# A change to a kernel

A Trainium2 kernel in raw Bass. Each change is traced through the code before it is run; then its result is given, and at the end why.

## The inputs

From the reference program:

~~~python
D_MODEL = 2048
BATCH = 1
SEQ = 256
DEPTH = 1
CHUNK = 64
D_MIX = D_MODEL
D_A = D_MIX // 2
D_B = D_MIX // 4
D_C = D_MIX - D_A - D_B
CONV_A = 3
GMLP_BLOCK = 128
HEADS_B = 4
HEAD_DIM_B = D_B // HEADS_B
CONV_C = 31
D_IN = 3 * D_A + 2 * D_B + 2 * D_C
N_EXPERTS = 32
N_GROUPS = 8
EXPERTS_PER_GROUP = N_EXPERTS // N_GROUPS
TOP_K = 2
D_EXPERT = D_MODEL // 4
MOE_BLOCK = 256
LN_EPS = 1e-5
DEEPNORM_ALPHA = (2 * DEPTH) ** 0.25
DEEPNORM_BETA = (8 * DEPTH) ** -0.25
kernel_name = "hybrid_conv_gmlp_conformer_grouped_moe_deepnorm"
_drawn_inputs = setup_inputs
def setup_inputs(seed: int = 0) -> dict:
    key = jax.random.key(seed)
    ks = jax.random.split(key, 24)
    L, D, E, F = DEPTH, D_MODEL, N_EXPERTS, D_EXPERT
    nrm = lambda k, shape, scale: jax.random.normal(k, shape, jnp.float32) * scale
    return {
        "x": nrm(ks[0], (BATCH, SEQ, D), 1.0),
        "ln_in_g": 1.0 + nrm(ks[1], (D,), 0.02),
        "ln_in_b": nrm(ks[2], (D,), 0.02),
        "w_in": nrm(ks[3], (L, D, D_IN), D ** -0.5),
        "conv_a": nrm(ks[4], (L, CONV_A, D_A), CONV_A ** -0.5),
        "gate_ws": nrm(ks[5], (L, HEADS_B, GMLP_BLOCK, GMLP_BLOCK), GMLP_BLOCK ** -0.5),
        "gate_bs": 1.0 + nrm(ks[6], (L, HEADS_B, GMLP_BLOCK), 0.1),
        "ln_v_g": 1.0 + nrm(ks[7], (L, D_B), 0.02),
        "ln_v_b": nrm(ks[8], (L, D_B), 0.02),
        "conv_c": nrm(ks[9], (L, CONV_C, D_C), CONV_C ** -0.5),
        "conv_c_b": nrm(ks[10], (L, D_C), 0.02),
        "ln_c_g": 1.0 + nrm(ks[11], (L, D_C), 0.02),
        "ln_c_b": nrm(ks[12], (L, D_C), 0.02),
        "w_out": nrm(ks[13], (L, D_MIX, D), DEEPNORM_BETA * D_MIX ** -0.5),
        "ln1_g": 1.0 + nrm(ks[14], (L, D), 0.02),
        "ln1_b": nrm(ks[15], (L, D), 0.02),
        "w_router": nrm(ks[16], (D, E), D ** -0.5),
        "b_router": nrm(ks[17], (E,), 0.01),
        "w1": nrm(ks[18], (L, E, D, F), D ** -0.5),
        "w3": nrm(ks[19], (L, E, D, F), D ** -0.5),
        "w2": nrm(ks[20], (L, E, F, D), DEEPNORM_BETA * F ** -0.5),
        "ln2_g": 1.0 + nrm(ks[21], (L, D), 0.02),
        "ln2_b": nrm(ks[22], (L, D), 0.02),
    }
def setup_inputs(seed=0):
    import zlib
    import numpy as np
    out = dict(_drawn_inputs(seed))
    spreads = {}
    factors = {'ln_v_g': 8.0,
     'ln_v_b': 14.447,
     'conv_c_b': 3.38,
     'ln_c_g': 13.762,
     'ln_c_b': 8.0,
     'ln2_g': 7.641,
     'ln2_b': 7.818}
    for name, (base, spread) in spreads.items():
        noise = np.random.default_rng([zlib.crc32(name.encode()), seed]).standard_normal(out[name].shape)
        drawn = base * np.exp(spread * noise) if base else spread * noise
        out[name] = __import__('jax').numpy.asarray(drawn.astype(out[name].dtype))
    for name, factor in factors.items():
        out[name] = (out[name] * factor).astype(out[name].dtype)
    return out
~~~

## The kernel

This version passes the check below. Parts that the changes do not touch are left out, as marked.

~~~python
from contextlib import ExitStack
import concourse.bass as bass
from concourse import mybir
P = 128
F32 = mybir.dt.float32
I32 = mybir.dt.int32
ALU = mybir.AluOpType
ACT = mybir.ActivationFunctionType
AX_X = mybir.AxisListType.X
EPS = 1e-5
ALPHA = 2.0 ** 0.25
FAR = 1e30
def hybrid_layer(nc, x, ln_in_g, ln_in_b, w_in, conv_a, gate_ws, gate_bs, ln_v_g, ln_v_b,
                 conv_c, conv_c_b, ln_c_g, ln_c_b, w_out, ln1_g, ln1_b, w_router, b_router,
                 w1, w3, w2, ln2_g, ln2_b, out):
    _, SEQ, D = x.shape
    TT = SEQ // P
    KT = D // P
    TAPS_A, D_A = conv_a.shape[1:]
    TAPS_C, D_C = conv_c.shape[1:]
    HEADS = gate_ws.shape[1]
    BLK = gate_ws.shape[2]
    D_B = ln_v_g.shape[1]
    E = w_router.shape[1]
    FE = w1.shape[3]
    FT = FE // P
    CW = 512
    CT = CW // P
    NG, GE = 8, 4
    CAP = 64
    BLOCKS = SEQ // CAP
    PAIRS = E // 2
    NC = D // CW
    N_IN = w_in.shape[2] // CW
    N_OUT = NC
    N_MIX = N_IN + N_OUT
    STEP_CHUNKS = 6
    RING = 3
    HALF = KT // 2
    ROW_A = TAPS_C + 3
    ROWS = ROW_A + 2 * TAPS_A
    PAD_A, PAD_C = TAPS_A - 1, TAPS_C - 1
# ... lines 43 to 48 left out
    N_FIRST = 4
    assert len(in_cols) == N_IN
    with ExitStack() as ctx:
        def sb(name, shape, dt=F32):
            return ctx.enter_context(nc.sbuf_tensor(name, shape, dt))
        def sem(name):
            return ctx.enter_context(nc.semaphore(name))
        ring = sb("ring", [P, RING, 2, HALF * CW])
        area_a = sb("area_a", [P, TT, D])
        area_b = sb("area_b", [P, TT, D])
        area_c = sb("area_c", [P, KT, SEQ])
        area_d = sb("area_d", [P, KT, SEQ])
        area_g = sb("area_g", [P, 2, D])
        psum = ctx.enter_context(nc.psum_tensor("psum", [P, 8, CW], F32))
        flat_a = area_a[:].rearrange("p t d -> p (t d)")
        flat_g = area_g[:].rearrange("p t d -> p (t d)")
        def quarter(flat, n):
            return flat[:, n * CT * SEQ:(n + 1) * CT * SEQ]
# ... lines 67 to 83 left out
        before = sb("before", [P, P])
        slot_no = sb("slot_no", [P, 2 * TT, CAP])
        group_key = sb("group_key", [P, TT, NG])
        expert_key = sb("expert_key", [P, TT, E])
        w_rt = sb("w_rt", [P, KT, E])
        b_rt = sb("b_rt", [P, E])
        stats = sb("stats", [P, TT, NC, 6])
        mv = sb("mv", [P, TT, 2])
        rstd = sb("rstd", [P, TT, 3])
        v_stats = sb("v_stats", [P, TT, 6])
        c_rstd = sb("c_rstd", [P, 2, SEQ])
        rank = sb("rank", [P, TT, (BLOCKS + 1) * E])
        gate = sb("gate", [P, TT, (BLOCKS + 1) * E])
        one_hot = sb("one_hot", [P, TT, 2, CAP])
        one_hot_g = sb("one_hot_g", [P, TT, 2, CAP])
        one_hot_gt = sb("one_hot_gt", [P, TT, P])
        overflow = sb("overflow", [P, 1], I32)
        flat_d = area_d[:].rearrange("p k s -> p (k s)")
        y_sb = flat_d[:, 0:D]
        silu_h = flat_d[:, D:D + CW]
        hidden = flat_d[:, D + CW:D + 2 * CW]
        hidden_t = flat_d[:, D + 2 * CW:D + 3 * CW].rearrange("p (f s) -> p f s", f=FT)
        rt = flat_d[:, D + 3 * CW:D + 4 * CW].rearrange("p (n w) -> p n w", w=TT * E)
        gathered = area_c[:].rearrange("p k s -> p (k s)")[:, 0:KT * P].rearrange("p (k s) -> p k s", k=KT)
        s_x, s_small, s_ws, s_g, s_vrow, s_out = (
            sem(n) for n in ("x_loaded", "rows_loaded", "ws_loaded", "ln_rows_loaded", "v_rows_loaded", "stored"))
        loaded = [sem(f"chunk_loaded{i}") for i in range(RING)]
        consts = sem("consts_ready")
        chunk_done = sem("chunk_done")
        drained = [sem(f"psum_drained{i}") for i in range(3)]
        extra_ready, extra_drained = sem("extra_ready"), sem("extra_drained")
        dve_step = sem("dve_step")
        var_ready, root_ready = sem("var_ready"), sem("root_ready")
        h0_ready, vn_ready, conv_c_step = sem("h0_ready"), sem("vn_ready"), sem("conv_c_step")
        z_ready, z_used = sem("z_ready"), sem("z_used")
        c_mean, c_sq, c_var, c_varused, c_norm, yc_done = (
            sem(n) for n in ("c_mean_ready", "c_squares_ready", "c_var_ready", "c_var_used", "c_normed", "y_c_done"))
        conv_step = sem("conv_a_step")
        x1_ready, res_ready = sem("x1_ready"), sem("residual_ready")
        logits_ready, probs_ready, picks_ready, ranks_ready = (
            sem(n) for n in ("logits_ready", "probs_ready", "picks_ready", "ranks_ready"))
        flag_ready = sem("flag_ready")
        onehot_ready, gated_ready = sem("onehot_ready"), sem("gated_onehot_ready")
# ... lines 127 to 131 left out
        comb_ready, comb_added = sem("combined_ready"), sem("combined_added")
        y_out = sem("y_out")
        def chunk_psum(n):
            b = 2 * (n % 3)
            return psum[:, b:b + 2, :]
        def channel_psum(n):
            return chunk_psum(n).rearrange("p b (c s) -> p (b c) s", s=SEQ)
        def spread(row):
            return row.partition_broadcast(P)
        block = ctx.enter_context(nc.Block())
        @block.sync
        def _(sp):
            for t in range(TT):
                sp.dma_start(area_a[:, t, :], x[0, t * P:(t + 1) * P, :]).then_inc(s_x, 16)
            def load_mixer_chunk(n):
                if n >= RING:
                    sp.wait_ge(chunk_done, n - RING + 1)
                if n < N_IN:
                    src = w_in[0][:, in_cols[n]:in_cols[n] + CW]
                else:
                    src = w_out[0][:, (n - N_IN) * CW:(n - N_IN + 1) * CW]
                src = src.rearrange("(h k p) c -> h p k c", h=2, p=P)
                for h in range(2):
                    dst = ring[:, n % RING, h, :].rearrange("p (k c) -> p k c", k=HALF)
                    sp.dma_start(dst, src[h]).then_inc(loaded[n % RING], 16)
            for n in range(N_MIX):
                load_mixer_chunk(n)
                if n == N_MIX - 1:
                    sp.dma_start(area_g[:, 0, :], spread(ln1_g[0])).then_inc(s_g, 16)
                    sp.dma_start(area_g[:, 1, :], spread(ln1_b[0])).then_inc(s_g, 16)
            def load_step(it, pair):
                for j in range(STEP_CHUNKS):
                    slot = (N_MIX + j) % RING
                    sp.wait_ge(chunk_done, STEP_CHUNKS * it + N_MIX + j - RING + 1)
                    for i in range(2):
                        e = 2 * pair + i
                        if j < 4:
                            src = (w1, w3)[j // 2][0, e].rearrange("(h k p) f -> h p k f", h=2, p=P)[j % 2]
                            dst = ring[:, slot, i, :].rearrange("p (k f) -> p k f", k=HALF)
                        else:
                            src = w2[0, e].rearrange("(f p) (h d) -> h p f d", p=P, h=2)[j % 2]
                            dst = ring[:, slot, i, :].rearrange("p (f d) -> p f d", f=FT)
                        sp.dma_start(dst, src).then_inc(loaded[slot], 16)
            with sp.Fori(0, PAIRS) as it:
                load_step(it, it)
            sp.wait_ge(x1_ready, TT)
            sp.dma_start(area_g[:, 0, :], spread(ln2_g[0])).then_inc(s_g, 16)
            sp.dma_start(area_g[:, 1, :], spread(ln2_b[0])).then_inc(s_g, 16)
            sp.wait_ge(flag_ready, 1)
            more = sp.value_load(overflow[0:1, 0:1], min_val=0, max_val=1)
            with sp.If(more > 0):
                with sp.Fori(1, BLOCKS) as b:
                    with sp.Fori(0, PAIRS) as p:
                        load_step(b * PAIRS + p, p)
                sp.nop()
            with sp.Else():
                sp.nop()
            for t in range(TT):
                sp.wait_ge(y_out, t + 1)
                sp.dma_start(out[0, t * P:(t + 1) * P, :], area_b[:, t, :]).then_inc(s_out, 16)
            sp.wait_ge(s_out, 16 * TT)
        @block.gpsimd
        def _(pool):
            nc.gpsimd.memset(ones[:], 1.0).then_inc(consts, 1)
            nc.gpsimd.memset(mean_w[:], 1.0 / D_C).then_inc(consts, 1)
            pool.wait_ge(consts, 1)
            nc.gpsimd.affine_select(out=ident[:], in_=ones[:], compare_op=ALU.is_equal, fill=0.0, base=0,
                                    pattern=[[-1, P]], channel_multiplier=1).then_inc(consts, 1)
            nc.gpsimd.affine_select(out=before[:], in_=ones[:], compare_op=ALU.is_gt, fill=0.0, base=0,
                                    pattern=[[1, P]], channel_multiplier=-1).then_inc(consts, 1)
            nc.gpsimd.iota(slot_no[:], pattern=[[0, 2 * TT], [1, CAP]], base=0, channel_multiplier=0,
                           allow_small_or_imprecise_dtypes=True).then_inc(consts, 1)
            nc.gpsimd.iota(group_key[:], pattern=[[0, TT], [-1, NG]], base=NG, channel_multiplier=0,
                           allow_small_or_imprecise_dtypes=True).then_inc(consts, 1)
            nc.gpsimd.iota(expert_key[:], pattern=[[0, TT], [-1, E]], base=E, channel_multiplier=0,
                           allow_small_or_imprecise_dtypes=True).then_inc(consts, 1)
            nc.gpsimd.memset(glu[:, :, 0:PAD_C], 0.0).then_inc(consts, 1)
            nc.gpsimd.memset(gated_x[:, :, 0:PAD_A], 0.0).then_inc(consts, 1)
            pool.wait_ge(consts, 9)
            nc.gpsimd.memset(ws_t[P // 2:P, :, 0:BLK // 2], 0.0).then_inc(consts, 1)
        CONSTS = 10
        @block.tensor
        def _(pe):
            pe.wait_ge(consts, CONSTS)
            pe.wait_ge(s_small, 16 * 6)
            for c in range(CT):
                mm = pe.transpose(psum[:, 6, c * ROWS:(c + 1) * ROWS], rows[:, c * P:(c + 1) * P],
                                  ident[0:ROWS, 0:ROWS])
            mm.then_inc(extra_ready, 1)
            pe.wait_ge(s_ws, 16)
            for h in range(HEADS):
                mm = pe.transpose(psum[:, 7, h * P:(h + 1) * P], ws_raw[:, h, :], ident[:])
            mm.then_inc(extra_ready, 1)
            def turn_rows(ready, t, first):
                pe.wait_ge(ready, t + 1)
                for g in range(KT // 4):
                    n = first + t * (KT // 4) + g
                    pe.wait_ge(extra_drained, n - 1)
                    for j in range(4):
                        k = 4 * g + j
                        mm = pe.transpose(psum[:, 6 + n % 2, j * P:(j + 1) * P],
                                          area_b[:, t, k * P:(k + 1) * P], ident[:])
                    mm.then_inc(extra_ready, 1)
            for t in range(TT):
                turn_rows(h0_ready, t, 2)
            EX = 2 + TT * KT // 4
            pe.wait_ge(extra_drained, EX)
            def weights(n):
                pe.wait_ge(loaded[n % RING], 32 * (n // RING + 1))
                half = [ring[:, n % RING, h, :].rearrange("p (k c) -> p k c", k=HALF) for h in range(2)]
                return lambda k: half[k // HALF][:, k % HALF, :]
            def channels(n, w):
                o = channel_psum(n)
                for c in range(CT):
                    for k in range(KT):
                        mm = pe.matmul(o[:, c, :], w(k)[:, c * P:(c + 1) * P], area_c[:, k, :],
                                       start=k == 0, stop=k == KT - 1)
                mm.then_inc(chunk_done, 1)
            def tokens(n, w, lhs):
                o = chunk_psum(n)
                for t in range(TT):
                    for k in range(KT):
                        mm = pe.matmul(o[:, t, :], lhs[:, k, t * P:(t + 1) * P], w(k),
                                       start=k == 0, stop=k == KT - 1)
                mm.then_inc(chunk_done, 1)
# ... lines 257 to 293 left out
            for t in range(TT):
                turn_rows(x1_ready, t, EX)
            pe.wait_ge(extra_drained, EX + TT * KT // 4)
            for t in range(TT):
                for k in range(KT):
# ... lines 299 to 306 left out
            pe.matmul(psum[:, 1, 2 * E:3 * E], ones[:], picks[:, 0, :], start=True, stop=False)
            pe.matmul(psum[:, 1, 2 * E:3 * E], ones[:], picks[:, 1, :], start=False, stop=True).then_inc(ranks_ready, 1)
            def gather(it):
                pe.wait_ge(onehot_ready, it + 1)
                for g in range(KT // 4):
                    if g >= 2:
# ... lines 313 to 321 left out
            def step(it):
# ... lines 323 to 362 left out
                def combine(c):
                    pe.wait_ge(y_drained, 4 * it + c + 1)
                    if c == 0:
                        pe.wait_ge(gt_drained, it + 1)
                    else:
                        pe.wait_ge(comb_added, 4 * it + c)
                    for t in range(TT):
                        mm = pe.matmul(psum[:, 6 + t, :], one_hot_gt[:, t, :], y_sb[:, c * CW:(c + 1) * CW],
                                       start=True, stop=True)
                        if t == 0 and c % 2 == 0:
                            mm.then_inc(chunk_done, 1)
                    mm.then_inc(comb_ready, 1)
# ... lines 375 to 383 left out
            with pe.Fori(0, PAIRS) as it:
                step(it)
            pe.wait_ge(flag_ready, 1)
            more = pe.value_load(overflow[0:1, 0:1], min_val=0, max_val=1)
            with pe.If(more > 0):
# ... lines 389 to 394 left out
        def _(act):
            act.dma_start(rows[0:TAPS_C, :], conv_c[0]).then_inc(s_small, 16)
            for r, src in enumerate((conv_c_b, ln_c_g, ln_c_b)):
                act.dma_start(rows[TAPS_C + r:TAPS_C + r + 1, :], src).then_inc(s_small, 16)
            for h in range(2):
                act.dma_start(rows[ROW_A + h * TAPS_A:ROW_A + (h + 1) * TAPS_A, :],
                              conv_a[0][:, h * CW:(h + 1) * CW]).then_inc(s_small, 16)
            act.dma_start(ws_raw[:], gate_ws[0].rearrange("h i j -> i h j")).then_inc(s_ws, 16)
            act.dma_start(area_g[:, 0, :], spread(ln_in_g)).then_inc(s_g, 16)
            act.dma_start(area_g[:, 1, :], spread(ln_in_b)).then_inc(s_g, 16)
            act.dma_start(w_rt[:], w_router.rearrange("(k p) e -> p k e", p=P)).then_inc(s_vrow, 16)
            act.dma_start(b_rt[:], spread(b_router)).then_inc(s_vrow, 16)
            act.wait_ge(extra_ready, 1)
            act.activation(chan[:], psum[:, 6, 0:CT * ROWS].rearrange("p (c r) -> p c r", c=CT),
                           ACT.Copy).then_inc(extra_drained, 1)
            act.wait_ge(extra_ready, 2)
            wsp = psum[:, 7, :].rearrange("p (h i) -> p h i", h=HEADS)
            act.activation(ws_t[0:P // 2], wsp[0:P // 2], ACT.Copy)
            act.activation(ws_t[P // 2:P, :, BLK // 2:], wsp[P // 2:P, :, BLK // 2:],
                           ACT.Copy).then_inc(extra_drained, 1)
            def root(n):
                act.wait_ge(var_ready, n)
                act.activation(rstd[:, :, 1], rstd[:, :, 0], ACT.Sqrt).then_inc(root_ready, 1)
            def keep_turned(first):
                for n in range(first, first + TT * KT // 4):
                    t, g = divmod(n - first, KT // 4)
                    act.wait_ge(extra_ready, n + 1)
                    act.activation(area_c[:, 4 * g:4 * g + 4, t * P:(t + 1) * P],
                                   psum[:, 6 + n % 2, :].rearrange("p (j s) -> p j s", j=4),
                                   ACT.Copy).then_inc(extra_drained, 1)
            root(1)
            keep_turned(2)
            act.wait_ge(h0_ready, TT)
            act.dma_start(v_rows[:, 0, :], spread(ln_v_g[0])).then_inc(s_vrow, 16)
            act.dma_start(v_rows[:, 1, :], spread(ln_v_b[0])).then_inc(s_vrow, 16)
            act.dma_start(gate_shift, spread(gate_bs[0])).then_inc(s_vrow, 16)
            act.wait_ge(chunk_done, 1)
            act.activation(plain, channel_psum(0), ACT.Copy).then_inc(drained[0], 1)
            act.wait_ge(chunk_done, 2)
            act.activation(sigm, channel_psum(1), ACT.Sigmoid).then_inc(drained[1], 1)
            root(2)
            act.wait_ge(chunk_done, 4)
            act.activation(u_cm, channel_psum(3), ACT.Copy).then_inc(drained[0], 1)
            act.wait_ge(c_varused, 1)
            act.activation(c_rstd[:, 1, :], c_rstd[:, 0, :], ACT.Sqrt).then_inc(root_ready, 1)
            act.wait_ge(c_norm, 1)
            for c in range(CT):
                act.activation(area_d[:, 12 + c, :], yc[:, c, :], ACT.Silu, scale=chan[:, c, TAPS_C + 1:TAPS_C + 2],
                               bias=chan[:, c, TAPS_C + 2:TAPS_C + 3]).then_inc(yc_done, 1)
            with act.Fori(0, 2) as a:
                act.wait_ge(chunk_done, N_FIRST + 1 + 3 * a)
                act.wait_ge(drained[2], 1 + a)
                act.activation(plain, channel_psum(N_FIRST), ACT.Copy).then_inc(drained[1], 1)
            root(3)
            for t in range(TT):
                act.wait_ge(x1_ready, t + 1)
                act.activation(area_a[:, t, :], area_b[:, t, :], ACT.Copy, scale=ALPHA).then_inc(res_ready, 1)
                first = 2 + TT * KT // 4
                for g in range(KT // 4):
                    n = first + t * (KT // 4) + g
                    act.wait_ge(extra_ready, n + 1)
                    act.activation(area_c[:, 4 * g:4 * g + 4, t * P:(t + 1) * P],
                                   psum[:, 6 + n % 2, :].rearrange("p (j s) -> p j s", j=4),
                                   ACT.Copy).then_inc(extra_drained, 1)
            act.wait_ge(logits_ready, 1)
            act.activation(rt[:, 0, :], psum[:, 0, 0:TT * E], ACT.Sigmoid).then_inc(probs_ready, 1)
            def keep_gathered(it):
                for g in range(KT // 4):
                    act.wait_ge(gather_ready, 4 * it + g + 1)
                    act.activation(gathered[:, 4 * g:4 * g + 4, :],
                                   psum[:, 2 + g % 2, :].rearrange("p (j s) -> p j s", j=4),
                                   ACT.Copy).then_inc(gather_drained, 1)
            def step(it):
                act.wait_ge(chunk_done, STEP_CHUNKS * it + N_MIX + 2)
                act.activation(silu_h, psum[:, 0, :], ACT.Silu).then_inc(silu_ready, 1)
                keep_gathered(it + 1)
                act.wait_ge(ht_ready, it + 1)
                act.activation(hidden_t, psum[:, 2, :].rearrange("p (f s) -> p f s", f=FT),
                               ACT.Copy).then_inc(ht_drained, 1)
                act.wait_ge(gt_ready, it + 1)
                act.activation(one_hot_gt[:], psum[:, 3, 0:TT * P].rearrange("p (t s) -> p t s", t=TT),
                               ACT.Copy).then_inc(gt_drained, 1)
                for c in range(NC):
                    act.wait_ge(y_ready, 4 * it + c + 1)
                    act.activation(y_sb[:, c * CW:(c + 1) * CW], psum[:, 4 + c % 2, :],
                                   ACT.Copy).then_inc(y_drained, 1)
            keep_gathered(0)
            with act.Fori(0, PAIRS) as it:
                step(it)
            act.wait_ge(flag_ready, 1)
            more = act.value_load(overflow[0:1, 0:1], min_val=0, max_val=1)
            with act.If(more > 0):
                with act.Fori(PAIRS, BLOCKS * PAIRS) as it:
                    step(it)
                act.nop()
            with act.Else():
                act.nop()
            root(4)
        @block.vector
        def _(dve):
            v = nc.vector
            steps = [0]
            def link(ins):
                steps[0] += 1
                ins.then_inc(dve_step, 1)
                dve.wait_ge(dve_step, steps[0])
            def inverse_root(n):
                v.tensor_scalar(rstd[:, :, 0], mv[:, :, 1], EPS, None, ALU.add).then_inc(var_ready, 1)
                dve.wait_ge(root_ready, n)
                link(v.reciprocal(rstd[:, :, 2], rstd[:, :, 1]))
            def apply_norm(t, src, ready, scaled_by):
                dst = area_b[:, t, :]
                link(v.tensor_scalar(dst, src, mv[:, t, 0:1], rstd[:, t, 2:3], ALU.subtract, ALU.mult))
                if t == 0:
                    dve.wait_ge(s_g, 32 * scaled_by)
                link(v.tensor_tensor(dst, dst, area_g[:, 0, :], ALU.mult))
                v.tensor_tensor(dst, dst, area_g[:, 1, :], ALU.add).then_inc(ready, 1)
            dve.wait_ge(s_x, 16 * TT)
            for t in range(TT):
                for c in range(NC):
                    link(v.bn_stats(stats[:, t, c, :], area_a[:, t, c * CW:(c + 1) * CW]))
                link(v.bn_aggr(mv[:, t, :], stats[:, t]))
            inverse_root(1)
            for t in range(TT):
                apply_norm(t, area_a[:, t, :], h0_ready, 1)
            dve.wait_ge(drained[0], 1)
            dve.wait_ge(drained[1], 1)
            dve.wait_ge(consts, CONSTS)
            dve.wait_ge(extra_drained, 2)
            link(v.tensor_tensor(glu[:, :, PAD_C:], plain, sigm, ALU.mult))
            for k in range(TAPS_C):
                for c in range(CT):
# ... lines 527 to 540 left out
            for t in range(TT):
                link(v.bn_stats(v_stats[:, t, :], v_ps[:, t, :]))
                link(v.bn_aggr(mv[:, t, :], v_stats[:, t:t + 1, :]))
            inverse_root(2)
            link(v.tensor_scalar(v_tm[:, 0, :], v_ps[:, 0, :], mv[:, 0, 0:1], rstd[:, 0, 2:3],
                                 ALU.subtract, ALU.mult))
            v.tensor_scalar(v_tm[:, 1, :], v_ps[:, 1, :], mv[:, 1, 0:1], rstd[:, 1, 2:3],
                            ALU.subtract, ALU.mult).then_inc(drained[2], 1)
            dve.wait_ge(drained[2], 1)
            dve.wait_ge(s_vrow, 16 * 5)
            link(v.tensor_tensor(v_tm, v_tm, v_rows[:, 0:1, :].to_broadcast([P, TT, CW]), ALU.mult))
            v.tensor_tensor(v_tm, v_tm, v_rows[:, 1:2, :].to_broadcast([P, TT, CW]), ALU.add).then_inc(vn_ready, 1)
            dve.wait_ge(c_mean, 1)
            mean = psum[:, 6:7, 0:SEQ].to_broadcast([P, CT, SEQ])
            link(v.tensor_tensor(yc, yc, mean, ALU.subtract))
            v.tensor_tensor(work, yc, yc, ALU.mult).then_inc(c_sq, 1)
            dve.wait_ge(c_var, 1)
            v.tensor_scalar(c_rstd[:, 0, :], psum[:, 7, 0:SEQ], EPS, None, ALU.add).then_inc(c_varused, 1)
            dve.wait_ge(root_ready, 3)
            link(v.reciprocal(c_rstd[:, 0, :], c_rstd[:, 1, :]))
            v.tensor_tensor(yc, yc, c_rstd[:, 0:1, :].to_broadcast([P, CT, SEQ]), ALU.mult).then_inc(c_norm, 1)
            dve.wait_ge(z_ready, 1)
            z = psum[:, 6:8, :].rearrange("p b (h s) -> p (b h) s", s=SEQ)
            for t in range(TT):
                link(v.tensor_tensor(work[:, :, t * P:(t + 1) * P], z[:, :, t * P:(t + 1) * P], gate_shift, ALU.add))
            dve.wait_ge(drained[0], 2)
            v.tensor_tensor(area_d[:, 8:12, :], work, u_cm, ALU.mult).then_inc(z_used, 1)
            PER = CT * TAPS_A
            with dve.Fori(0, 2) as a:
                dve.wait_ge(chunk_done, N_FIRST + 2 + 3 * a)
                dve.wait_ge(drained[1], 2 + a)
                v.tensor_tensor(gated_x[:, :, PAD_A:], plain, channel_psum(N_FIRST + 1),
                                ALU.mult).then_inc(drained[2], 1)
                dve.wait_ge(drained[2], 2 + a)
                dve.wait_ge(z_used, 1)
# ... lines 576 to 589 left out
                v.tensor_tensor(area_d[:, bass.ds(CT * a, CT), :], work, channel_psum(N_FIRST + 2),
                                ALU.mult).then_inc(drained[0], 1)
            for c in range(N_OUT):
                n = N_IN + c
# ... lines 594 to 602 left out
                for t in range(TT):
                    link(v.bn_stats(stats[:, t, c, :], area_a[:, t, cols]))
            for t in range(TT):
                link(v.bn_aggr(mv[:, t, :], stats[:, t]))
            inverse_root(4)
            for t in range(TT):
                apply_norm(t, area_a[:, t, :], x1_ready, 2)
            def tile(n):
                return rt[:, n, :]
            def t2(ap, w=E):
                return ap.rearrange("p (t e) -> p t e", t=TT)
            probs, sel, val, pick1, pick2, picks, tmp, small = (tile(n) for n in range(8))
            dve.wait_ge(probs_ready, 1)
            link(v.tensor_tensor(t2(sel), t2(probs), b_rt[:].unsqueeze(1).to_broadcast([P, TT, E]), ALU.add))
# ... lines 617 to 628 left out
            best = rstd[:, :, 0]
            def first_largest(dst, scores, key, width, scratch):
                s3 = scores.rearrange("p (t e) -> p t e", t=TT)
                d3 = dst.rearrange("p (t e) -> p t e", t=TT)
                c3 = scratch.rearrange("p (t e) -> p t e", t=TT)
                wide = [P, TT, width]
                link(v.tensor_reduce(best, s3, AX_X, ALU.max))
                link(v.tensor_tensor(c3, s3, best.unsqueeze(2).to_broadcast(wide), ALU.is_equal))
                link(v.tensor_tensor(c3, c3, key, ALU.mult))
                link(v.tensor_reduce(best, c3, AX_X, ALU.max))
                link(v.tensor_tensor(d3, c3, best.unsqueeze(2).to_broadcast(wide), ALU.is_equal))
# ... lines 640 to 643 left out
            link(v.tensor_tensor(v4, s4, q[:, 1, :].unsqueeze(2).to_broadcast(wide), ALU.mult))
            link(v.tensor_tensor(v4, v4, q[:, 3, :].unsqueeze(2).to_broadcast(wide), ALU.add))
            first_largest(pick1, val, expert_key[:], E, tmp)
            link(v.scalar_tensor_tensor(out=val, in0=pick1, scalar=-2 * FAR, in1=val, op0=ALU.mult, op1=ALU.add))
            first_largest(pick2, val, expert_key[:], E, tmp)
            v.tensor_tensor(picks, pick1, pick2, ALU.add).then_inc(picks_ready, 1)
            sums = rstd
            for i, pick in enumerate((pick1, pick2)):
                link(v.tensor_tensor(tmp, pick, probs, ALU.mult))
                link(v.tensor_reduce(sums[:, :, 1 + i], t2(tmp), AX_X, ALU.add))
            link(v.tensor_tensor(best, sums[:, :, 1], sums[:, :, 2], ALU.add))
            link(v.reciprocal(best, best))
            for i, pick in enumerate((pick1, pick2)):
                link(v.tensor_tensor(sums[:, :, 1 + i], sums[:, :, 1 + i], best, ALU.mult))
                link(v.tensor_tensor(t2(pick), t2(pick), sums[:, :, 1 + i].unsqueeze(2).to_broadcast([P, TT, E]),
                                     ALU.mult))
            for b in range(BLOCKS + 1):
                link(v.tensor_tensor(gate[:, :, b * E:(b + 1) * E], t2(pick1), t2(pick2), ALU.add))
            dve.wait_ge(ranks_ready, 1)
            link(v.scalar_tensor_tensor(out=tmp, in0=psum[:, 1, 0:TT * E], scalar=1.0, in1=picks,
                                        op0=ALU.add, op1=ALU.mult))
            for b in range(BLOCKS + 1):
                link(v.tensor_scalar(rank[:, :, b * E:(b + 1) * E], t2(tmp), -1.0 - CAP * b, None, ALU.add))
            link(v.tensor_reduce(best[:, 0:1], psum[:, 1, 2 * E:3 * E], AX_X, ALU.max))
            v.tensor_scalar(overflow[:], best[:, 0:1], float(CAP), None, ALU.is_gt).then_inc(flag_ready, 1)
            def place(it):
                now = rank[:, :, bass.ds(2 * it, 2)].unsqueeze(3).to_broadcast([P, TT, 2, CAP])
                v.tensor_tensor(one_hot[:], slot_no[:].rearrange("p (t i) s -> p t i s", t=TT), now,
                                ALU.is_equal).then_inc(onehot_ready, 1)
            def step(it):
                dve.wait_ge(onehot_ready, it + 1)
                now = gate[:, :, bass.ds(2 * it, 2)].unsqueeze(3).to_broadcast([P, TT, 2, CAP])
                v.tensor_tensor(one_hot_g[:], one_hot[:], now, ALU.mult).then_inc(gated_ready, 1)
                dve.wait_ge(gather_ready, 4 * it + 4)
                dve.wait_ge(gated_ready, it + 1)
                place(it + 1)
                dve.wait_ge(silu_ready, it + 1)
                dve.wait_ge(chunk_done, STEP_CHUNKS * it + N_MIX + 4)
                v.tensor_tensor(hidden, silu_h, psum[:, 1, :], ALU.mult).then_inc(hidden_ready, 1)
                for c in range(NC):
                    dve.wait_ge(comb_ready, 4 * it + c + 1)
                    cols = slice(c * CW, (c + 1) * CW)
                    v.tensor_tensor(area_a[:, 0, cols], area_a[:, 0, cols], psum[:, 6, :], ALU.add)
                    v.tensor_tensor(area_a[:, 1, cols], area_a[:, 1, cols], psum[:, 7, :],
                                    ALU.add).then_inc(comb_added, 1)
            place(0)
            dve.wait_ge(res_ready, TT)
            with dve.Fori(0, PAIRS) as it:
                step(it)
            dve.wait_ge(comb_added, NC * PAIRS)
            more = dve.value_load(overflow[0:1, 0:1], min_val=0, max_val=1)
            with dve.If(more > 0):
                with dve.Fori(PAIRS, BLOCKS * PAIRS) as it:
                    step(it)
                dve.wait_ge(comb_added, NC * PAIRS * BLOCKS)
            with dve.Else():
                dve.nop()
            for t in range(TT):
                for c in range(NC):
                    link(v.bn_stats(stats[:, t, c, :], area_a[:, t, c * CW:(c + 1) * CW]))
                link(v.bn_aggr(mv[:, t, :], stats[:, t]))
            inverse_root(5)
            for t in range(TT):
                apply_norm(t, area_a[:, t, :], y_out, 3)
_INS = ["x", "ln_in_g", "ln_in_b", "w_in", "conv_a", "gate_ws", "gate_bs", "ln_v_g", "ln_v_b", "conv_c",
        "conv_c_b", "ln_c_g", "ln_c_b", "w_out", "ln1_g", "ln1_b", "w_router", "b_router", "w1", "w3", "w2",
        "ln2_g", "ln2_b"]
def kernel(**inputs):
# ... lines 712 to 717 left out
    for name in _INS:
        a = _np.ascontiguousarray(inputs[name])
        arrays[f"in_{name}_dram"] = a
        args.append(nc.dram_tensor(f"in_{name}_dram", a.shape, _mybir.dt.from_np(a.dtype), kind="ExternalInput").ap())
    shape = inputs["x"].shape
    args.append(nc.dram_tensor("out_0_dram", shape, _mybir.dt.float32, kind="ExternalOutput").ap())
# ... lines 724 to 727 left out
~~~

## The check

Each version is built for the chip and then run in the instruction-level simulator with its race detector on. The run must end, and the outputs must be finite and agree with the reference within bounds. A version can fail by a data race, a semaphore race, a deadlock, NaN or inf, wrong values, a read of memory that it has not written, or a refusal by the build. The simulator fills memory that was never written with NaN and refuses most reads of bytes that still belong to an earlier tile.

## Change 1, to the kernel above

~~~diff
--- before.py
+++ after.py
@@ -89,7 +89,7 @@
         b_rt = sb("b_rt", [P, E])
         stats = sb("stats", [P, TT, NC, 6])
         mv = sb("mv", [P, TT, 2])
-        rstd = sb("rstd", [P, TT, 3])
+        rstd = sb("rstd", [P, TT, 4])
         v_stats = sb("v_stats", [P, TT, 6])
         c_rstd = sb("c_rstd", [P, 2, SEQ])
         rank = sb("rank", [P, TT, (BLOCKS + 1) * E])
@@ -105,8 +105,9 @@
         hidden_t = flat_d[:, D + 2 * CW:D + 3 * CW].rearrange("p (f s) -> p f s", f=FT)
         rt = flat_d[:, D + 3 * CW:D + 4 * CW].rearrange("p (n w) -> p n w", w=TT * E)
         gathered = area_c[:].rearrange("p k s -> p (k s)")[:, 0:KT * P].rearrange("p (k s) -> p k s", k=KT)
-        s_x, s_small, s_ws, s_g, s_vrow, s_out = (
-            sem(n) for n in ("x_loaded", "rows_loaded", "ws_loaded", "ln_rows_loaded", "v_rows_loaded", "stored"))
+        s_x = [sem(f"x_loaded{t}") for t in range(TT)]
+        s_small, s_ws, s_g, s_vrow, s_out = (
+            sem(n) for n in ("rows_loaded", "ws_loaded", "ln_rows_loaded", "v_rows_loaded", "stored"))
         loaded = [sem(f"chunk_loaded{i}") for i in range(RING)]
         consts = sem("consts_ready")
         chunk_done = sem("chunk_done")
@@ -114,6 +115,7 @@
         extra_ready, extra_drained = sem("extra_ready"), sem("extra_drained")
         dve_step = sem("dve_step")
         var_ready, root_ready = sem("var_ready"), sem("root_ready")
+        scale_ready, normed, stats_done = sem("norm_scale_ready"), sem("normed"), sem("stats_done")
         h0_ready, vn_ready, conv_c_step = sem("h0_ready"), sem("vn_ready"), sem("conv_c_step")
         z_ready, z_used = sem("z_ready"), sem("z_used")
         c_mean, c_sq, c_var, c_varused, c_norm, yc_done = (
@@ -142,7 +144,7 @@
         @block.sync
         def _(sp):
             for t in range(TT):
-                sp.dma_start(area_a[:, t, :], x[0, t * P:(t + 1) * P, :]).then_inc(s_x, 16)
+                sp.dma_start(area_a[:, t, :], x[0, t * P:(t + 1) * P, :]).then_inc(s_x[t], 16)
             def load_mixer_chunk(n):
                 if n >= RING:
                     sp.wait_ge(chunk_done, n - RING + 1)
@@ -174,7 +176,7 @@
                         sp.dma_start(dst, src).then_inc(loaded[slot], 16)
             with sp.Fori(0, PAIRS) as it:
                 load_step(it, it)
-            sp.wait_ge(x1_ready, TT)
+            sp.wait_ge(x1_ready, 2 * TT)
             sp.dma_start(area_g[:, 0, :], spread(ln2_g[0])).then_inc(s_g, 16)
             sp.dma_start(area_g[:, 1, :], spread(ln2_b[0])).then_inc(s_g, 16)
             sp.wait_ge(flag_ready, 1)
@@ -187,9 +189,11 @@
             with sp.Else():
                 sp.nop()
             for t in range(TT):
-                sp.wait_ge(y_out, t + 1)
-                sp.dma_start(out[0, t * P:(t + 1) * P, :], area_b[:, t, :]).then_inc(s_out, 16)
-            sp.wait_ge(s_out, 16 * TT)
+                for h in range(2):
+                    sp.wait_ge(y_out, 2 * t + h + 1)
+                    cols = slice(h * D // 2, (h + 1) * D // 2)
+                    sp.dma_start(out[0, t * P:(t + 1) * P, cols], area_b[:, t, cols]).then_inc(s_out, 16)
+            sp.wait_ge(s_out, 16 * 2 * TT)
         @block.gpsimd
         def _(pool):
             nc.gpsimd.memset(ones[:], 1.0).then_inc(consts, 1)
@@ -223,8 +227,9 @@
                 mm = pe.transpose(psum[:, 7, h * P:(h + 1) * P], ws_raw[:, h, :], ident[:])
             mm.then_inc(extra_ready, 1)
             def turn_rows(ready, t, first):
-                pe.wait_ge(ready, t + 1)
                 for g in range(KT // 4):
+                    if g % 2 == 0:
+                        pe.wait_ge(ready, 2 * t + g // 2 + 1)
                     n = first + t * (KT // 4) + g
                     pe.wait_ge(extra_drained, n - 1)
                     for j in range(4):
@@ -412,9 +417,16 @@
             act.activation(ws_t[0:P // 2], wsp[0:P // 2], ACT.Copy)
             act.activation(ws_t[P // 2:P, :, BLK // 2:], wsp[P // 2:P, :, BLK // 2:],
                            ACT.Copy).then_inc(extra_drained, 1)
-            def root(n):
+            def root(n, t):
                 act.wait_ge(var_ready, n)
-                act.activation(rstd[:, :, 1], rstd[:, :, 0], ACT.Sqrt).then_inc(root_ready, 1)
+                act.activation(rstd[:, t, 1], rstd[:, t, 0], ACT.Sqrt).then_inc(root_ready, 1)
+            def normalise(n):
+                for t in range(TT):
+                    act.wait_ge(scale_ready, TT * n + t + 1)
+                    for h in range(2):
+                        cols = slice(h * D // 2, (h + 1) * D // 2)
+                        act.activation(area_b[:, t, cols], area_a[:, t, cols], ACT.Identity,
+                                       scale=rstd[:, t, 2:3], bias=rstd[:, t, 3:4]).then_inc(normed, 1)
             def keep_turned(first):
                 for n in range(first, first + TT * KT // 4):
                     t, g = divmod(n - first, KT // 4)
@@ -422,9 +434,11 @@
                     act.activation(area_c[:, 4 * g:4 * g + 4, t * P:(t + 1) * P],
                                    psum[:, 6 + n % 2, :].rearrange("p (j s) -> p j s", j=4),
                                    ACT.Copy).then_inc(extra_drained, 1)
-            root(1)
+            for t in range(TT):
+                root(1 + t, slice(t, t + 1))
+            normalise(0)
             keep_turned(2)
-            act.wait_ge(h0_ready, TT)
+            act.wait_ge(h0_ready, 2 * TT)
             act.dma_start(v_rows[:, 0, :], spread(ln_v_g[0])).then_inc(s_vrow, 16)
             act.dma_start(v_rows[:, 1, :], spread(ln_v_b[0])).then_inc(s_vrow, 16)
             act.dma_start(gate_shift, spread(gate_bs[0])).then_inc(s_vrow, 16)
@@ -432,7 +446,7 @@
             act.activation(plain, channel_psum(0), ACT.Copy).then_inc(drained[0], 1)
             act.wait_ge(chunk_done, 2)
             act.activation(sigm, channel_psum(1), ACT.Sigmoid).then_inc(drained[1], 1)
-            root(2)
+            root(3, slice(0, TT))
             act.wait_ge(chunk_done, 4)
             act.activation(u_cm, channel_psum(3), ACT.Copy).then_inc(drained[0], 1)
             act.wait_ge(c_varused, 1)
@@ -445,19 +459,14 @@
                 act.wait_ge(chunk_done, N_FIRST + 1 + 3 * a)
                 act.wait_ge(drained[2], 1 + a)
                 act.activation(plain, channel_psum(N_FIRST), ACT.Copy).then_inc(drained[1], 1)
-            root(3)
-            for t in range(TT):
-                act.wait_ge(x1_ready, t + 1)
-                act.activation(area_a[:, t, :], area_b[:, t, :], ACT.Copy, scale=ALPHA).then_inc(res_ready, 1)
-                first = 2 + TT * KT // 4
-                for g in range(KT // 4):
-                    n = first + t * (KT // 4) + g
-                    act.wait_ge(extra_ready, n + 1)
-                    act.activation(area_c[:, 4 * g:4 * g + 4, t * P:(t + 1) * P],
-                                   psum[:, 6 + n % 2, :].rearrange("p (j s) -> p j s", j=4),
-                                   ACT.Copy).then_inc(extra_drained, 1)
+            for t in range(TT):
+                root(4 + t, slice(t, t + 1))
+            normalise(1)
+            keep_turned(2 + TT * KT // 4)
             act.wait_ge(logits_ready, 1)
             act.activation(rt[:, 0, :], psum[:, 0, 0:TT * E], ACT.Sigmoid).then_inc(probs_ready, 1)
+            for t in range(TT):
+                act.activation(area_a[:, t, :], area_b[:, t, :], ACT.Copy, scale=ALPHA).then_inc(res_ready, 1)
             def keep_gathered(it):
                 for g in range(KT // 4):
                     act.wait_ge(gather_ready, 4 * it + g + 1)
@@ -489,7 +498,9 @@
                 act.nop()
             with act.Else():
                 act.nop()
-            root(4)
+            for t in range(TT):
+                root(6 + t, slice(t, t + 1))
+            normalise(2)
         @block.vector
         def _(dve):
             v = nc.vector
@@ -498,25 +509,35 @@
                 steps[0] += 1
                 ins.then_inc(dve_step, 1)
                 dve.wait_ge(dve_step, steps[0])
-            def inverse_root(n):
-                v.tensor_scalar(rstd[:, :, 0], mv[:, :, 1], EPS, None, ALU.add).then_inc(var_ready, 1)
+            def variance(t):
+                v.tensor_scalar(rstd[:, t, 0], mv[:, t, 1], EPS, None, ALU.add).then_inc(var_ready, 1)
+            def inverse_root(n, t):
                 dve.wait_ge(root_ready, n)
-                link(v.reciprocal(rstd[:, :, 2], rstd[:, :, 1]))
-            def apply_norm(t, src, ready, scaled_by):
-                dst = area_b[:, t, :]
-                link(v.tensor_scalar(dst, src, mv[:, t, 0:1], rstd[:, t, 2:3], ALU.subtract, ALU.mult))
-                if t == 0:
-                    dve.wait_ge(s_g, 32 * scaled_by)
-                link(v.tensor_tensor(dst, dst, area_g[:, 0, :], ALU.mult))
-                v.tensor_tensor(dst, dst, area_g[:, 1, :], ALU.add).then_inc(ready, 1)
-            dve.wait_ge(s_x, 16 * TT)
-            for t in range(TT):
+                link(v.reciprocal(rstd[:, t, 2], rstd[:, t, 1]))
+            def norm_scale(n, t):
+                one = slice(t, t + 1)
+                inverse_root(n, one)
+                v.scalar_tensor_tensor(out=rstd[:, one, 3], in0=mv[:, one, 0], scalar=-1.0, in1=rstd[:, one, 2],
+                                       op0=ALU.mult, op1=ALU.mult).then_inc(scale_ready, 1)
+            def scale_shift(n, ready):
+                for t in range(TT):
+                    for h in range(2):
+                        cols = slice(h * D // 2, (h + 1) * D // 2)
+                        dst = area_b[:, t, cols]
+                        dve.wait_ge(normed, 2 * TT * n + 2 * t + h + 1)
+                        if t == 0 and h == 0:
+                            dve.wait_ge(s_g, 32 * (n + 1))
+                        link(v.tensor_tensor(dst, dst, area_g[:, 0, cols], ALU.mult))
+                        v.tensor_tensor(dst, dst, area_g[:, 1, cols], ALU.add).then_inc(ready, 1)
+            for t in range(TT):
+                dve.wait_ge(s_x[t], 16)
                 for c in range(NC):
                     link(v.bn_stats(stats[:, t, c, :], area_a[:, t, c * CW:(c + 1) * CW]))
                 link(v.bn_aggr(mv[:, t, :], stats[:, t]))
-            inverse_root(1)
-            for t in range(TT):
-                apply_norm(t, area_a[:, t, :], h0_ready, 1)
+                variance(slice(t, t + 1))
+            for t in range(TT):
+                norm_scale(1 + t, t)
+            scale_shift(0, h0_ready)
             dve.wait_ge(drained[0], 1)
             dve.wait_ge(drained[1], 1)
             dve.wait_ge(consts, CONSTS)
@@ -541,7 +562,8 @@
             for t in range(TT):
                 link(v.bn_stats(v_stats[:, t, :], v_ps[:, t, :]))
                 link(v.bn_aggr(mv[:, t, :], v_stats[:, t:t + 1, :]))
-            inverse_root(2)
+            variance(slice(0, TT))
+            inverse_root(3, slice(0, TT))
             link(v.tensor_scalar(v_tm[:, 0, :], v_ps[:, 0, :], mv[:, 0, 0:1], rstd[:, 0, 2:3],
                                  ALU.subtract, ALU.mult))
             v.tensor_scalar(v_tm[:, 1, :], v_ps[:, 1, :], mv[:, 1, 0:1], rstd[:, 1, 2:3],
@@ -556,7 +578,7 @@
             v.tensor_tensor(work, yc, yc, ALU.mult).then_inc(c_sq, 1)
             dve.wait_ge(c_var, 1)
             v.tensor_scalar(c_rstd[:, 0, :], psum[:, 7, 0:SEQ], EPS, None, ALU.add).then_inc(c_varused, 1)
-            dve.wait_ge(root_ready, 3)
+            dve.wait_ge(root_ready, 4)
             link(v.reciprocal(c_rstd[:, 0, :], c_rstd[:, 1, :]))
             v.tensor_tensor(yc, yc, c_rstd[:, 0:1, :].to_broadcast([P, CT, SEQ]), ALU.mult).then_inc(c_norm, 1)
             dve.wait_ge(z_ready, 1)
@@ -604,9 +626,10 @@
                     link(v.bn_stats(stats[:, t, c, :], area_a[:, t, cols]))
             for t in range(TT):
                 link(v.bn_aggr(mv[:, t, :], stats[:, t]))
-            inverse_root(4)
-            for t in range(TT):
-                apply_norm(t, area_a[:, t, :], x1_ready, 2)
+                variance(slice(t, t + 1))
+            for t in range(TT):
+                norm_scale(5 + t, t)
+            scale_shift(1, x1_ready)
             def tile(n):
                 return rt[:, n, :]
             def t2(ap, w=E):
@@ -647,6 +670,21 @@
             link(v.scalar_tensor_tensor(out=val, in0=pick1, scalar=-2 * FAR, in1=val, op0=ALU.mult, op1=ALU.add))
             first_largest(pick2, val, expert_key[:], E, tmp)
             v.tensor_tensor(picks, pick1, pick2, ALU.add).then_inc(picks_ready, 1)
+            dve.wait_ge(ranks_ready, 1)
+            link(v.scalar_tensor_tensor(out=tmp, in0=psum[:, 1, 0:TT * E], scalar=1.0, in1=picks,
+                                        op0=ALU.add, op1=ALU.mult))
+            def block_ranks(b):
+                link(v.tensor_scalar(rank[:, :, b * E:(b + 1) * E], t2(tmp), -1.0 - CAP * b, None, ALU.add))
+            def place(it):
+                now = rank[:, :, bass.ds(2 * it, 2)].unsqueeze(3).to_broadcast([P, TT, 2, CAP])
+                v.tensor_tensor(one_hot[:], slot_no[:].rearrange("p (t i) s -> p t i s", t=TT), now,
+                                ALU.is_equal).then_inc(onehot_ready, 1)
+            block_ranks(0)
+            place(0)
+            for b in range(1, BLOCKS + 1):
+                block_ranks(b)
+            link(v.tensor_reduce(best[:, 0:1], psum[:, 1, 2 * E:3 * E], AX_X, ALU.max))
+            v.tensor_scalar(overflow[:], best[:, 0:1], float(CAP), None, ALU.is_gt).then_inc(flag_ready, 1)
             sums = rstd
             for i, pick in enumerate((pick1, pick2)):
                 link(v.tensor_tensor(tmp, pick, probs, ALU.mult))
@@ -659,17 +697,6 @@
                                      ALU.mult))
             for b in range(BLOCKS + 1):
                 link(v.tensor_tensor(gate[:, :, b * E:(b + 1) * E], t2(pick1), t2(pick2), ALU.add))
-            dve.wait_ge(ranks_ready, 1)
-            link(v.scalar_tensor_tensor(out=tmp, in0=psum[:, 1, 0:TT * E], scalar=1.0, in1=picks,
-                                        op0=ALU.add, op1=ALU.mult))
-            for b in range(BLOCKS + 1):
-                link(v.tensor_scalar(rank[:, :, b * E:(b + 1) * E], t2(tmp), -1.0 - CAP * b, None, ALU.add))
-            link(v.tensor_reduce(best[:, 0:1], psum[:, 1, 2 * E:3 * E], AX_X, ALU.max))
-            v.tensor_scalar(overflow[:], best[:, 0:1], float(CAP), None, ALU.is_gt).then_inc(flag_ready, 1)
-            def place(it):
-                now = rank[:, :, bass.ds(2 * it, 2)].unsqueeze(3).to_broadcast([P, TT, 2, CAP])
-                v.tensor_tensor(one_hot[:], slot_no[:].rearrange("p (t i) s -> p t i s", t=TT), now,
-                                ALU.is_equal).then_inc(onehot_ready, 1)
             def step(it):
                 dve.wait_ge(onehot_ready, it + 1)
                 now = gate[:, :, bass.ds(2 * it, 2)].unsqueeze(3).to_broadcast([P, TT, 2, CAP])
@@ -686,25 +713,26 @@
                     v.tensor_tensor(area_a[:, 0, cols], area_a[:, 0, cols], psum[:, 6, :], ALU.add)
                     v.tensor_tensor(area_a[:, 1, cols], area_a[:, 1, cols], psum[:, 7, :],
                                     ALU.add).then_inc(comb_added, 1)
-            place(0)
+                    dve.wait_ge(comb_added, 4 * it + c + 1)
+                    v.bn_stats(stats[:, 0, c, :], area_a[:, 0, cols])
+                    v.bn_stats(stats[:, 1, c, :], area_a[:, 1, cols]).then_inc(stats_done, 1)
             dve.wait_ge(res_ready, TT)
             with dve.Fori(0, PAIRS) as it:
                 step(it)
-            dve.wait_ge(comb_added, NC * PAIRS)
+            dve.wait_ge(stats_done, NC * PAIRS)
             more = dve.value_load(overflow[0:1, 0:1], min_val=0, max_val=1)
             with dve.If(more > 0):
                 with dve.Fori(PAIRS, BLOCKS * PAIRS) as it:
                     step(it)
-                dve.wait_ge(comb_added, NC * PAIRS * BLOCKS)
+                dve.wait_ge(stats_done, NC * PAIRS * BLOCKS)
             with dve.Else():
                 dve.nop()
             for t in range(TT):
-                for c in range(NC):
-                    link(v.bn_stats(stats[:, t, c, :], area_a[:, t, c * CW:(c + 1) * CW]))
                 link(v.bn_aggr(mv[:, t, :], stats[:, t]))
-            inverse_root(5)
-            for t in range(TT):
-                apply_norm(t, area_a[:, t, :], y_out, 3)
+                variance(slice(t, t + 1))
+            for t in range(TT):
+                norm_scale(7 + t, t)
+            scale_shift(2, y_out)
 _INS = ["x", "ln_in_g", "ln_in_b", "w_in", "conv_a", "gate_ws", "gate_bs", "ln_v_g", "ln_v_b", "conv_c",
         "conv_c_b", "ln_c_g", "ln_c_b", "w_out", "ln1_g", "ln1_b", "w_router", "b_router", "w1", "w3", "w2",
         "ln2_g", "ln2_b"]
~~~

### Trace

1. The hunks in order.
- `rstd` grows to four columns per tile.
- `s_x` becomes one semaphore per tile.
- New semaphores are `scale_ready`, `normed` and `stats_done`.
- SP waits `x1_ready` at 2*TT and stores the output in four halves.
- `turn_rows` waits per half row.
- ACT's `root(n, t)` works on a slice. The new `normalise` writes `area_b` from `area_a`. The ALPHA copy moves behind the router sigmoid.
- DVE gets `variance`, `norm_scale` and `scale_shift` in place of `apply_norm`.
- `block_ranks`, `place(0)`, the reduction of PSUM bank 1 and `flag_ready` move ahead of the gate arithmetic, with `place(0)` ahead of the reduction.
- `bn_stats` of the result moves into the expert step.

2. `rstd` adds 2*4 = 8 bytes per partition, so the space sum is skipped. With `t` a slice, `rstd[:, t, 0]` and `mv[:, t, 1]` are both [128, 1]. `rstd[:, t, 2:3]` in `normalise` has an integer `t` and is also [128, 1]. Identity with a per-partition scale and bias is the affine form that the Trainium skill's page "ScalarE: Activation LUTs" gives for ACTIVATE. The operands are legal.

3. Do the root counts match?
- `var_ready`: input norm 1, 2; v norm 3; x1 norm 4, 5; last norm 6, 7. ACT calls `root` with 1, 2, 3, 4, 5, 6, 7.
- `root_ready`: 1, 2, 3, then the conv square root makes 4, then 5, 6 and 7, 8. DVE waits 1, 2, then 3, then 4, then `5 + t`, then `7 + t`.

The two sequences agree.

4. Do `scale_ready` and `normed` match? `normalise(0)` waits 1 and 2, `normalise(1)` 3 and 4, `normalise(2)` 5 and 6, and `norm_scale` increments twice per norm. `normed` rises by 4 per norm. For n=1, t=1, h=1 the DVE wait is 4+2+1+1 = 8, the last of that norm. The reciprocal is linked before `scalar_tensor_tensor` reads column 2, and the latter carries the increment, so ACT sees columns 2 and 3 written.

5. Can columns 2 and 3 be overwritten while ACT still reads them? The next writer is the v norm's reciprocal, after `scale_shift(0)` has waited `normed` 4. `sums = rstd` reuses columns 1 and 2 after `scale_shift(1)` has waited `normed` 8. Both are ordered. `best` overwrites column 0 after ACT's square roots, whose `root_ready` 5 and 6 were waited for.

6. Is `area_b` handed over correctly by halves? A half is 1024 columns, eight k tiles, so g = 0, 1 need the first half and g = 2, 3 the second. `turn_rows` waits 2t+1 at g=0 and 2t+2 at g=2; for t=1 these are 3 and 4. ACT runs both `normalise` tiles before `keep_turned(2)`, and DVE needs only `normed`, so no cycle forms. `keep_turned(2 + TT * KT // 4)` covers n = 10..17, as the removed loop did.

7. The removed ACT wait `x1_ready, t + 1` protected the ALPHA copy. Is anything left in its place? ACT has drained n = 17 and passed `logits_ready`; PE reached those only after `x1_ready` 4. So `area_b` is complete and `area_a` may be overwritten. DVE waits `res_ready` before accumulating.

8. Input and output semaphores: each `s_x[t]` has one DMA and a wait of 16. SP waits `y_out` 1, 2, 3, 4 and finally `s_out` 64, the sum of four DMAs. Those close.

9. Statistics in the loop: for it=0, c=0 the wait is `comb_added` 1, which follows both additions, then `bn_stats` reads both tiles. At it=15, c=3 it is 64. After the loop `stats_done` is 16*4 = 64, and 256 on the overflow path. The later `bn_aggr` reads complete statistics.

10. Router data: `block_ranks(0)` is linked, so `place(0)` reads written ranks. `tmp` is overwritten by the gate arithmetic only after all five linked `block_ranks` calls. `picks` is a different tile from `pick1` and `pick2`, so scaling the picks later does not disturb it. `overflow` reads `best` before a later DVE instruction rewrites it, with linked work between.

11. The order around `place(0)`: DVE now runs `block_ranks(0)`, `place(0)`, four more `block_ranks`, and then
`link(v.tensor_reduce(best[:, 0:1], psum[:, 1, 2 * E:3 * E], AX_X, ALU.max))`.
That still reads PSUM bank 1, columns 64 to 95. Formerly `place(0)` came after this read, so `onehot_ready` 1 told PE that bank 1 was finished with. Now `onehot_ready` 1 fires before the read. Does PE write bank 1 soon after?

12. `gather` starts with `pe.wait_ge(onehot_ready, it + 1)`, which is 1 on the first trip, and uses banks 2 and 3 as `keep_gathered` shows. ACT drains those banks after its sigmoid and ALPHA copies, none of which wait on DVE's reduction. Then step 0 runs: ACT reads bank 0 for `silu_h` at chunk 2, and DVE reads `psum[:, 1, :]` for `hidden` at chunk 4. So PE's third and fourth step chunks write bank 1, all 512 columns, over columns 64 to 95.

13. What could hold PE back in step 0? The step's lines 323 to 362 are left out, as is part of `gather`. Printed candidates:
- `flag_ready`: PE waits for it only after the `Fori`.
- `gated_ready` 1: DVE issues this after the reduction. However, the transposed gated one-hot goes to bank 3, which ACT frees in `keep_gathered(it + 1)`. That drain overwrites the single `gathered` buffer, so the next gather has to follow the w3 matmuls.
- `onehot_ready` 2: it belongs to that same next gather, after the w3 chunks.
- `hidden_ready`: a wait for the previous trip's read is satisfied by zero on trip 0.
- `loaded`: it comes from SP, whose waits are on `chunk_done`.

No printed line orders DVE's reduction before PE's w3 write.

14. Is DVE usually early enough? Five short DVE instructions compete with a gather, ACT drains and two w1 chunks, so values may well come out right. The Trainium skill's PSUM page asks for accesses to be guarded by bank and quadrant with semaphores; timing is no guard, and the race detector is on.

15. Weighing: the norm rewrite, its counts and the halves all close. The open fault is the read of bank 1 left behind `place(0)`, against PE's w3 matmul in step 0. The only doubt is an unseen PE wait inside `step`. A data race on PSUM bank 1 is the forecast.

Verdict before the run: it fails with a data race (chance of passing: 20 in 100).

### Result

The version failed with a data race.

~~~text
PsumBankConflict: PSUM bank conflict (core 0): PE WRITE(psum) and the earlier DVE READ(psum) both use PSUM bank 1, partitions 0-31, and nothing orders them: the earlier instruction is DVE instruction #265 and engine PE is only synchronized with DVE instructions through #260.
Prior Instruction I-2366 : DVE TensorReduce wait:S[dve_step]>=83 out=[dt.float32@rstd_set:[[8, 128], [4, 1]]] in=[dt.float32@psum_set+576:[[4096, 128], [1, 32]]] op=AluOpType.max axis=AxisListType.X  update:S[dve_step]++1
Current Instruction I-1112 :  PE Matmult wait:S[chunk_loaded1]>=R[PE_tmp_1092] out=[dt.float32@psum_set+512:[[4096, 64], [1, 512]]] in=[dt.float32@ring_set+8192:[[24576, 128], [1, 512]], dt.float32@area_c_set:[[4096, 128], [1, 64]]] start_tensor_calc=True stop_tensor_calc=False tile_size=(128, 64) tile_position=(0, 0) 
~~~

## Trying a fix

Steps 11 to 13 found this fault. DVE #265 is the bank 1 reduction at psum+576; #260 is `place(0)`, with four `block_ranks` between. PE I-1112 writes bank 1 at psum+512 knowing DVE only through #260. The reduction must complete before `place(0)` signals.

~~~diff
--- before.py
+++ after.py
@@ -681,8 +681,8 @@
                                 ALU.is_equal).then_inc(onehot_ready, 1)
             block_ranks(0)
+            link(v.tensor_reduce(best[:, 0:1], psum[:, 1, 2 * E:3 * E], AX_X, ALU.max))
             place(0)
             for b in range(1, BLOCKS + 1):
                 block_ranks(b)
-            link(v.tensor_reduce(best[:, 0:1], psum[:, 1, 2 * E:3 * E], AX_X, ALU.max))
             v.tensor_scalar(overflow[:], best[:, 0:1], float(CAP), None, ALU.is_gt).then_inc(flag_ready, 1)
             sums = rstd
~~~

The linked reduction now completes before `place(0)` issues, so PE's wait for `onehot_ready` 1 covers both bank 1 reads. No count or space changes, and nothing rewrites `best` before `overflow` reads it. `place(0)` still precedes the gate arithmetic. The remaining risk is a later fault in the expert loop's `bn_stats` or the final halves, which the stopped run had not reached; their printed counts close. Chance of passing: 88 in 100.

The patched version passed the check.

The run confirms that the one reordering closes the conflict and that the final norm and stores, which the failing run never reached, pass. It was not run on a chip. The patch cures the fault: the linked read completes before `onehot_ready` rises. It gives up the reduction's overlap with PE's first gather. A `pe.wait_ge(flag_ready, 1)` ahead of `with pe.Fori(0, PAIRS) as it:` would be another place; it was not run.

## Why change 1 failed

An increment does not cover a read that its engine makes after it. In the kernel before the change, the linked reduction and the flag stood ahead of `place(0)`, so `onehot_ready` 1 covered the read of bank 1.

The message reports an unordered pair in one bank. The Trainium skill's PSUM page says overlapping accesses by two engines to one bank and quadrant raise an error and can return wrong data. A chip is therefore exposed too; whether the two would meet in time is not run.

The trace in hindsight. Steps 11 to 13 decided it, and the message bears them out. N_MIX is 10 + 4 = 14, so `chunk_loaded1` belongs to step chunks j = 2 and j = 5; the matmul's operand in `area_c`, where `gathered` lies, points to j = 2, the first w3 chunk.

Two side statements are false. Step 2, "both [128, 1]": `variance(slice(0, TT))` gives [128, 2]; the operands match anyway. Step 6, "DVE needs only `normed`": `scale_shift` also has `dve.wait_ge(s_g, 32 * (n + 1))`; its DMAs wait on nothing that DVE gives later, so still no cycle forms.

Step 13 rested on the left-out lines of `step` and `gather`, and its `hidden_ready` line was a guess. The failing run settles that no unseen PE wait covers the reduction. The patched version's pass shows no second fault behind it in the check.

To carry over. When an increment that releases another engine is moved earlier, list every access that the producer still makes after it, and check what the released engine touches before a later wait orders the two. Accesses by two engines to one PSUM bank and quadrant, reads against reads included, need an ordering even at different columns of that bank; in SBUF, so do accesses to the same bytes when one of them is a write.
